# A change to a kernel

A Trainium2 kernel in Tile. Each change is traced through the code before it is run; then its result is given, and at the end why.

## The inputs

From the reference program:

~~~python
D_MODEL = 1024
BATCH = 1
SEQ = 256
DEPTH = 2
CHUNK = 64
Q_BLOCK = 128
D_MIX = D_MODEL
D_FF = 2816
CONV_K = 4
EPS = 1e-6
ROPE_THETA = 10000.0
GDN_HEADS = 4
GDN_DK = 64
GDN_DV = 64
GDN_QK_W = GDN_HEADS * GDN_DK
GDN_W = GDN_HEADS * GDN_DV
DIFF_HEADS = 4
DIFF_DH = 32
DIFF_DV = 2 * DIFF_DH
DIFF_QK_W = 2 * DIFF_HEADS * DIFF_DH
DIFF_W = DIFF_HEADS * DIFF_DV
SSD_HEADS = 4
SSD_P = 64
SSD_N = 128
SSD_G = 2
SSD_W = SSD_HEADS * SSD_P
MLSTM_HEADS = 4
MLSTM_DH = 64
MLSTM_W = MLSTM_HEADS * MLSTM_DH
IN_SPLITS = (GDN_QK_W, GDN_QK_W, GDN_W, GDN_W, GDN_HEADS, GDN_HEADS,
             DIFF_QK_W, DIFF_QK_W, DIFF_W,
             SSD_W, SSD_W + 2 * SSD_G * SSD_N, SSD_HEADS,
             MLSTM_W, MLSTM_W, MLSTM_W, MLSTM_W, MLSTM_HEADS, MLSTM_HEADS)
IN_COLS = sum(IN_SPLITS)
_first_inputs = first_inputs
_narrow_inputs = first_inputs
HEAD_DIM = 64
RET_HEADS = 4
RET_DK = 64
RET_DV = 128
DIL_HEADS = 4
SB_HEADS = 4
IN_WIDTH = sum(IN_SIZES)
BLOCK = 128
def setup_inputs(seed=0):
    out = dict(first_inputs(seed))
    for name, value in second_inputs(seed + 1).items():
        if name != "x":
            out[name + "_2"] = value
    return out
def setup_inputs(seed=0):
    import zlib
    import numpy as np
    out = dict(_drawn_inputs(seed))
    spreads = {}
    factors = {'b_ada_2': 2.992}
    for name, (base, spread) in spreads.items():
        noise = np.random.default_rng([zlib.crc32(name.encode()), seed]).standard_normal(out[name].shape)
        drawn = base * np.exp(spread * noise) if base else spread * noise
        out[name] = jnp.asarray(drawn.astype(out[name].dtype))
    for name, factor in factors.items():
        out[name] = (out[name] * factor).astype(out[name].dtype)
    return out
~~~

## The kernel

This version passes the check below. Parts that the changes do not touch are left out, as marked.

~~~python
import math
from contextlib import ExitStack
import numpy as np
import concourse.bass as bass
import concourse.tile as tile
from concourse import mybir
from concourse._compat import with_exitstack
F32 = mybir.dt.float32
F32R = mybir.dt.float32r
AF = mybir.ActivationFunctionType
ALU = mybir.AluOpType
AX = mybir.AxisListType
PSUM = bass.MemoryType.PSUM
NOSYNC = mybir.DependencyInfo(mybir.DependencyClass.NoSync, mybir.DependencyReason.DATA)
P = 128
D = 1024
S = 256
DFF = 2816
KD = D // P
# ... lines 20 to 25 left out
UNIT = 1024
NW = 6
NRAW = 4
NRL = 4
NLOC = 2
KA = 12
POOL_EVERY = 2
STAG = 6
# ... lines 34 to 36 left out
HALVES = [slice(0, 512), slice(512, 1024)]
# ... lines 38 to 40 left out
    same = (i[:, None] // 64) == (i[None, :] // 64)
# ... lines 42 to 70 left out
    ret = (f32(1.0) / (f32(10000.0) ** lin)).astype(f32)
    rope = (f32(1.0) / (f32(10000.0) ** (np.arange(0, 64, 2, dtype=f32) / f32(64)))).astype(f32)
# ... lines 73 to 79 left out
    diff = tt[None, :] - i[:, None]
# ... lines 81 to 112 left out
        (ps, pn), free = ap.ap[0], ap.ap[1:]
# ... lines 114 to 137 left out
    def op(self, eng, d, outs, ins, after=0.0):
# ... lines 139 to 155 left out
        self.eng, self.kind, self.clock = eng, kind, clock
# ... lines 157 to 175 left out
        ps = any(x.space == PSUM for x in outs + ins)
# ... lines 177 to 197 left out
class Kern:
    def __init__(self, ctx, tc, a, out, dbg=None):
        self.ctx, self.tc, self.a, self.out = ctx, tc, a, out
        self.clock = Clock()
        self.nc = Engines(tc.nc, self.clock)
        self.last_table = None
        self.done, self.local, self.table_end = [], None, 0.0
        self.nraw, self.nunit, self.ada_gen, self.ada_rate, self.ada_due = 0, 0, iter(()), 0.0, 0.0
    nbufs = {"pa": 4, "pb": 2, "pj": 2, "pg": 2, "po": 2, "tr": 2}
    def pool(self, name, bufs=1, ctx=None, **k):
        return (ctx or self.ctx).enter_context(self.tc.tile_pool(name=name, bufs=bufs, **k))
    def tl(self, pool, shape, tag, dt=F32, **k):
        t = pool.tile(list(shape), dt, tag=tag, name=tag, **k)
        self.clock.tile(t.tensor.name, tag, k.get("bufs") or self.nbufs.get(tag, 1))
        return t
# ... lines 213 to 237 left out
    def mul(self, out, a, b, eng=None):
        return self.tt(out, a, b, ALU.mult, eng)
# ... lines 240 to 248 left out
    def mm(self, out, lhsT, rhs, start=True, stop=True, **k):
        return self.nc.tensor.matmul(out, lhsT, rhs, start=start, stop=stop, **k)
    def tr(self, out, in_):
        return self.nc.tensor.transpose(out, in_, self.ident)
    def mm3(self, ps, l, r, start, stop):
        self.mm(ps, l[0], r[0], start, False)
        self.mm(ps, l[0], r[1], False, False)
        self.mm(ps, l[1], r[0], False, stop)
# ... lines 257 to 264 left out
    def unit(self, src, a, n):
        nc, w = self.nc, a * n
        where = next(self.local) if self.local else ""
        raw = self.raw()
        if where == "a":
            H, L = next(self.late)
        else:
            pool, nb = (self.lp, NLOC) if where else (self.wp, NW)
            L = self.tl(pool, [P, UNIT], "wL" + where, F32R, bufs=nb)
            H = self.tl(pool, [P, UNIT], "wH" + where, F32R, bufs=nb)
# ... lines 275 to 288 left out
    def unit_cols(self, w, spans):
        n = sum(c for _, c in spans)
        L = self.tl(self.wp, [P, UNIT], "wL", F32R, bufs=NW)
        H = self.tl(self.wp, [P, UNIT], "wH", F32R, bufs=NW)
        raw = self.raw()[:, :KD * n]
        o = 0
        for c0, c in spans:
# ... lines 296 to 302 left out
    def units(self, w, c0, n, kk, k0=0, k1=None):
        k1 = k1 or w.shape[0] // P
        return [(k, self.unit(w[k * P:(k + kk) * P, c0:c0 + n], kk, n)) for k in range(k0, k1, kk)]
# ... lines 306 to 309 left out
    def split_T(self, src, dst, nb, trp):
        for g in range(0, nb, 4):
            m = min(4, nb - g)
            p = self.tl(trp, [P, 512], "tr")
            for j in range(m):
                self.tr(p[:, j * P:(j + 1) * P], src[:, (g + j) * P:(g + j + 1) * P])
            pv = p[:, :m * P].rearrange("p (a n) -> p a n", a=m)
            H, L = dst[0][:, g:g + m], dst[1][:, g:g + m]
            self.nc.scalar.copy(H, pv)
            self.sub(L, pv, H.bitcast(F32))
    def tslice(self, hl, t):
        return hl[0][:, :, t * P:(t + 1) * P], hl[1][:, :, t * P:(t + 1) * P]
# ... lines 322 to 341 left out
    def half_T(self, h, t, n, trp):
        hl = self.tslice(self.hT, t)
# ... lines 344 to 361 left out
    def post_ln(self, t, acc, r, trp):
        V, x = self.nc.vector, self.x[t]
# ... lines 364 to 389 left out
    def ffn(self, wg, wu, wd, rows, tail, nrl=NRL):
        nc = self.nc
        with ExitStack() as ctx:
            big = self.pool("ffn", 1, ctx, reuse_waits="tile")
            pa = self.pool("pa", 4, ctx, space=PSUM, reuse_waits="tile")
            pb = self.pool("pb", 2, ctx, space=PSUM, reuse_waits="tile")
# ... lines 396 to 404 left out
            def act(k, n=1, tk=slice(0, S)):
                return [(aA[:, i, k:k + n, tk] if k < KA else aB[:, i, k - KA:k - KA + n, tk]) for i in range(2)]
            hH, hL = self.hT
            us = [self.units(w, 0, 512, 2) for w in (wg, wu)]
            for t in range(2):
                tk = slice(t * P, (t + 1) * P)
# ... lines 411 to 422 left out
            for c0 in range(512, DFF, 512):
                n = min(512, DFF - c0)
                nb = n // P
                sgs = []
                for m, w in enumerate((wg, wu)):
# ... lines 428 to 431 left out
                    for j, q in enumerate(ps):
# ... lines 433 to 436 left out
                        else:
                            sg, b = sgs[j], c0 // P + 2 * j
                            self.mul(sg, sg, q)
                            sv = sg.rearrange("p (a n) -> p a n", a=2)
                            H, L = act(b, 2)
                            nc.scalar.copy(H, sv)
                            self.sub(L, sv, H.bitcast(F32))
            acc = [[self.tl(pb, [P, 512], "pb") for _ in range(2)], [self.tl(pa, [P, 512], "pa") for _ in range(2)]]
# ... lines 445 to 451 left out
    def down(self, w, acc, lT, tail, stagger):
        K = w.shape[0] // P
        order = list(range(K))
# ... lines 455 to 465 left out
        us = []
# ... lines 467 to 474 left out
    def ada_pieces(self):
        nc, last = self.nc, None
        for l in range(LAYERS):
            for j in range(18):
                c0 = j * 512
                acc = self.tl(self.adap, [P, 512], "aacc")
                for k0 in range(0, KD, 2):
                    rv = self.raw().rearrange("p (a n) -> p a n", a=2)
# ... lines 483 to 494 left out
                H, L = (self.tl(self.adap, [P, 512], n, F32R) for n in ("aaH", "aaL"))
# ... lines 496 to 500 left out
    def ada_row(self, l, j, H, L):
        nc, c0, m = self.nc, j * 512, j // 2
        row = self.tl(self.adap, [1, 512], "arow", bufs=1)
        nc.sync.dma_start(row, self.a["b_ada_2"][l:l + 1, c0:c0 + 512])
        ps = self.tl(self.trp, [P, 512], "tr")
# ... lines 506 to 531 left out
    def proj_tok(self, hl, us, t, ps, n0, n):
        tk = slice(t * P, (t + 1) * P)
        for k0, (H, L) in us:
            for kk in range(H.shape[1]):
                k = k0 + kk
                self.mm3(ps, (hl[0][:, k, tk], hl[1][:, k, tk]), (H[:, kk, n0:n0 + n], L[:, kk, n0:n0 + n]),
                         k == 0, k == KD - 1)
    def proj_ch(self, hl, us, pss, b0=0):
        for k0, (H, L) in us:
            for i, ps in enumerate(pss):
                for b in range(2):
                    self.ws3(ps, b, H, L, slice(b0 + (2 * i + b) * P, b0 + (2 * i + b + 1) * P), k0)
# ... lines 544 to 546 left out
        self.act(e, e, AF.Exp, scale=-1.0)
        self.act(e, e, AF.Ln, bias=1.0)
        self.stt(out, x, 0.0, e, ALU.max, ALU.add)
    def conv(self, u, c, col, blocks, nblk=6, tmp=None):
        G = self.nc.gpsimd
# ... lines 552 to 561 left out
    def rope(self, o, x, cos, sin, tmp):
        b4 = lambda ap: ap.unsqueeze(1).unsqueeze(1).to_broadcast(list(x.shape))
        self.mul(o, x, b4(cos))
        self.mul(tmp, x, b4(sin))
        self.sub(o[:, :, 0], o[:, :, 0], tmp[:, :, 1])
        self.add(o[:, :, 1], o[:, :, 1], tmp[:, :, 0])
# ... lines 568 to 580 left out
    def flag(self, name, lat=0.0):
        self.flags[name] = max(self.clock.end, self.clock.pe) + lat
    def weave(self, fill, gens):
        ck = self.clock
        todo = [[*(g if isinstance(g, tuple) else (g, MARGIN)), 0.0] for g in gens]
        while todo or fill:
# ... lines 587 to 590 left out
            if i is not None:
                v = next(todo[i][0], None)
                if v is None:
# ... lines 594 to 596 left out
                continue
            v = next(fill, None) if fill else None
            if v is None:
                fill = None
            if not v and todo:
                assert fill or min(when) < math.inf, [c for _, _, c in todo]
                ck.pe = max(ck.pe, min([t for t in late if t < math.inf] or [ck.pe + 0.5]))
    def stream(self, jobs):
        us, nxt, held = {}, 0, 0
        for i, (n, _, steps) in enumerate(jobs):
            while nxt < len(jobs) and held + jobs[nxt][0] <= NW:
                held += jobs[nxt][0]
                us[nxt] = jobs[nxt][1]()
                nxt += 1
# ... lines 611 to 647 stand in the diff
            def steps(us):
                pss = [J() for _ in range(n // 256)]
                for k0, (H, L) in us:
                    for kk in range(0, H.shape[1], 2):
                        for i, ps in enumerate(pss):
                            for b in range(2):
                                c = slice((2 * i + b) * P, (2 * i + b + 1) * P)
                                self.ws3(ps, b, H[:, kk:kk + 2], L[:, kk:kk + 2], c, k0 + kk)
                            yield
                for i, ps in enumerate(pss):
                    evac(i, ps.rearrange("p (a n) -> p a n", a=2))
            return n // 128, lambda: self.units(w, c0, n, 1024 // n), steps
        def tok(c0, n, evac, after=None):
            def steps(us, ts=(0, 1)):
                for t in ts:
                    tk = slice(t * P, (t + 1) * P)
                    ps = J()
                    for k0, (H, L) in us:
                        while after and after not in self.flags:
                            yield False
                        for kk in range(H.shape[1]):
                            k = k0 + kk
                            self.mm3(ps[:, :n], (hl[0][:, k, tk], hl[1][:, k, tk]), (H[:, kk], L[:, kk]),
                                     k == 0, k == KD - 1)
                            if kk % 2 or n == 512:
                                yield
                    evac(t, ps[:, :n])
            return n // 128, lambda: self.units(w, c0, n, 1024 // n), steps
        return ch, tok
    def mixer1(self, l, rows, tail):
        nc = self.nc
        V, A, G = nc.vector, nc.scalar, nc.gpsimd
        w = self.a["w_in"][l]
        with ExitStack() as ctx:
            m = self.pool("mix1", 1, ctx, reuse_waits="tile")
            po = self.pool("po", 2, ctx, space=PSUM, reuse_waits="tile")
            pg = self.pool("pg", 2, ctx, space=PSUM, reuse_waits="tile")
            pj = self.pool("pj", 2, ctx, space=PSUM, reuse_waits="tile")
            trp = self.trp
            tl = lambda shape, tag, bufs=1: self.tl(m, shape, tag, bufs=bufs)
            J = lambda: self.tl(pj, [P, 512], "pj")
            GP = lambda: self.tl(pg, [P, 512], "pg")
# ... lines 690 to 696 stand in the diff
                def evac(i, ps):
                    if name not in T:
                        T[name] = tl([P, 6, S + 3], "upad")
                        G.memset(T[name][:, :, 0:3], 0.0)
                    b = 2 * (b0 + i)
                    A.copy(T[name][:, b:b + 2, 3:], ps)
                    self.flag(f"{name}{b0 + i}")
                return evac
            def small_units():
                return self.unit_cols(w, [(1024, 8), (2824, 4), (3852, 8)])
            def small(u):
                H, L = u
                hH, hL = self.hT
                ps = J()
                for k in range(KD):
                    self.mm3(ps[0:20, 0:S], (H[:, k], L[:, k]), (hH[:, k], hL[:, k]), k == 0, k == KD - 1)
# ... lines 713 to 721 left out
            def small_T():
                yield "smT"
                ps = self.tl(trp, [P, 512], "tr")
                for t in range(2):
                    nc.tensor.transpose(ps[:, t * 20:t * 20 + 20], T["smT"][:, t * P:(t + 1) * P], self.ident[0:20, 0:20])
                T["sm"] = tl([P, 2, 20], "sm")
                V.tensor_copy(T["sm"].rearrange("p t c -> p (t c)"), ps[:, 0:40])
                self.flag("small")
# ... lines 730 to 735 left out
            def keep(name, tag, eng):
                def evac(t, ps):
                    T[name, t] = tl([P, 256], tag, 2)
                    (A.copy if eng is A else V.tensor_copy)(T[name, t], ps)
                    self.flag(f"{name}{t}")
                return evac
# ... lines 742 to 749 left out
            def mv(t, ps):
                v1 = T["mv", t] = tl([P, 4, 65], "mv", 2)
                G.memset(v1[:, :, 64:65], 1.0)
                A.copy(v1[:, :, 0:64], r4(ps))
                self.flag(f"mv{t}")
            def ggate(t, ps):
                self.act(T["zg", t][:, 256:512], ps, AF.Silu)
                self.flag(f"gg{t}")
            def zgate(t, ps):
                g = T["zg", t] = tl([P, 512], "rope", 2)
                self.act(g[:, 0:256], ps, AF.Silu)
                self.flag(f"zg{t}")
            def ogate(t, ps):
                o = T["og", t] = tl([P, 256], "dv", 2)
                self.act(o, ps, AF.Exp, scale=-1.0)
                self.act(o, o, AF.Ln, bias=1.0)
                self.act(o, o, AF.Exp, scale=-1.0)
                self.flag(f"og{t}")
            qk, dv = tok(1032, 512, ropes), tok(1544, 256, keep("dv", "dv", V))
            def attn(us):
# ... lines 770 to 823 stand in the diff
        nc = self.nc
        V, A, G = nc.vector, nc.scalar, nc.gpsimd
        sp = self.sp1[l]
        f2 = lambda ap: ap.rearrange("p t h -> p (t h)")
        tl = lambda shape, tag, bufs=1: self.tl(m, shape, tag, bufs=bufs)
        half = [slice(0, 64), slice(64, 128)]
        E = {}
        def main():
# ... lines 832 to 839 left out
            self.act(beta, sml[:, :, 0:4], AF.Exp, scale=-1.0)
# ... lines 841 to 899 left out
            for hb in range(2):
                ps, hp = GP(), half[hb]
                for x in range(4):
                    t, hh = x // 2, x % 2
                    for q in range(2):
                        tok = slice(t * P + q * 64, t * P + q * 64 + 64)
# ... lines 906 to 925 left out
            for t in range(2):
# ... lines 927 to 942 left out
                for i in (2 * t, 2 * t + 1):
                    q = half[i % 2]
                    tok = slice(i * 64, i * 64 + 64)
# ... lines 946 to 980 left out
        def inverse(t):
# ... lines 982 to 990 left out
            for lv in range(6):
# ... lines 992 to 1001 left out
                if lv < 5:
                    for q in half:
                        V.transpose(N[q, js], T_[q, js])
                    yield 1
            self.flag(f"ginv{t}")
        def end():
            for t in range(2):
                yield f"gscan{t}"
                o = E["o", t]
                self.head_norm(m, o, 4, 64, None, o, "gn", V if t else G)
                self.mul(r4(o), r4(o), self.bm(sp["gdn_norm_g"], 4))
                yield 0.0
# ... lines 1014 to 1020 stand in the diff
        V, A, G = nc.vector, nc.scalar, nc.gpsimd
        sp = self.sp1[l]
        tl = lambda shape, tag, bufs=1: self.tl(m, shape, tag, bufs=bufs)
        sc = 32 ** -0.5
        qkT = tl([P, 4, S], "mqk")
        for t in range(2):
            yield f"rope{t}"
            ps = self.tl(trp, [P, 512], "tr")
            for i in range(4):
                self.tr(ps[:, i * P:(i + 1) * P], T["rope", t][:, i * P:(i + 1) * P])
            A.copy(qkT[:, :, t * P:(t + 1) * P], ps.rearrange("p (a n) -> p a n", a=4))
        for t in range(2):
            n = (t + 1) * P
            pT = tl([P, 4, 2, P], "oC")
            for j in range(2):
                e = tl([P, 4, S], "oA", 2)
                mx, rs = tl([P, 4], "dmx", 2), tl([P, 4], "drs", 2)
                for r in range(0, 4, 2):
                    yield 1.0
                    pss = [OP(), OP()]
# ... lines 1041 to 1053 left out
                rv = rs.rearrange("p (h two) -> p h two", two=2)
# ... lines 1055 to 1060 left out
                ps = self.tl(trp, [P, 512], "tr")
                for h in range(2):
                    for s in range(t + 1):
                        i = h * (t + 1) + s
                        self.tr(ps[:, i * P:(i + 1) * P], e[:, 2 * h, s * P:(s + 1) * P])
                A.copy(pT[:, 2 * j:2 * j + 2, 0:t + 1],
                       ps[:, :2 * n].rearrange("p (a s n) -> p a s n", a=2, s=t + 1))
            self.flag(f"diff{t}")
            yield 0.8
            ps = OP()
            for h in range(4):
                for s in range(t + 1):
                    self.mm(ps[:, h * 64:h * 64 + 64], pT[:, h, s], T["dv", s][:, h * 64:h * 64 + 64], s == 0, s == t)
            o = tl([P, 256], "ho", 8)
# ... lines 1075 to 1081 stand in the diff
        V, A, G = nc.vector, nc.scalar, nc.gpsimd
        sp = self.sp1[l]
        f2 = lambda ap: ap.rearrange("p t h -> p (t h)")
        tl = lambda shape, tag, bufs=1: self.tl(m, shape, tag, bufs=bufs)
        yield "small"
# ... lines 1087 to 1091 left out
        ps = OP()
# ... lines 1093 to 1095 left out
        A.copy(ac[:, 0:12], ps[:, 0:12])
        self.sub(ac[:, 12:16], ac[:, 8:12], ac[:, 0:4])
        yield "su2"
        c = tl([P, 6, S], "oB")
# ... lines 1100 to 1121 left out
        for g in range(2):
# ... lines 1123 to 1126 left out
            hs = slice(2 * g, 2 * g + 2)
# ... lines 1128 to 1132 left out
        ps = self.tl(trp, [P, 512], "tr")
        for i in range(4):
            self.tr(ps[:, i * P:(i + 1) * P], c[:, i % 2, (i // 2) * P:(i // 2 + 1) * P])
        r8 = lambda ap: ap.rearrange("p (h c) -> p h c", h=8)
        self.mul(r8(xd.rearrange("p t c -> p (t c)")), r8(ps), self.bc(f2(dt), 64))
        for t in range(2):
            self.mul(r4(xs[:, t]), r4(ps[:, t * 256:t * 256 + 256]), self.bc(sp["ssd_d"], 64))
        yield 2.0
        pss = []
        for t in range(2):
            ps = OP()
            for h in range(4):
                o = ps[:, h * 64:h * 64 + 64]
                hc = slice(h * 64, h * 64 + 64)
# ... lines 1147 to 1151 left out
            y = tl([P, 256], "ho", 8)
            self.add(y, xs[:, t], ps[:, 0:256])
            pss.append(y)
        self.flag("ssd")
        for t, y in enumerate(pss):
# ... lines 1157 to 1163 stand in the diff
        sp = self.sp1[l]
        f2 = lambda ap: ap.rearrange("p t h -> p (t h)")
        tl = lambda shape, tag, bufs=1: self.tl(m, shape, tag, bufs=bufs)
        yield "small"
        li, lf, y = tl([P, 2, 4], "mli"), tl([P, 2, 4], "mlf"), tl([P, 2, 4], "my")
# ... lines 1169 to 1174 left out
        ps = OP()
# ... lines 1176 to 1178 left out
        A.copy(B, ps[:, 0:12])
# ... lines 1180 to 1218 left out
        self.act(en, en, AF.Exp, scale=-1.0)
# ... lines 1220 to 1222 left out
        qk, v1 = T["mqk"], [T["mv", t] for t in range(2)] if ("mv", 1) in T else None
# ... lines 1224 to 1241 left out
        hs = []
        for t in range(2):
            yield 0.5
            ps = OP()
# ... lines 1246 to 1254 left out
            A.activation(dn, pv[:, :, 64], AF.Abs)
            self.tt(dn, dn, en[:, t], ALU.max)
            V.reciprocal(dn, dn)
            h_ = tl([P, 256], "ho", 8)
            self.mul(r4(h_), pv[:, :, 0:64], self.bc(dn, 64))
            hs.append(h_)
        self.flag("mlstm")
        for t, h_ in enumerate(hs):
# ... lines 1263 to 1269 stand in the diff
        self.const = self.pool("const")
        self.wp = self.pool("wp")
        self.sm = self.pool("sm")
        self.sc = self.pool("sc")
        self.adap = self.pool("adap")
        self.x = [self.tl(self.const, [P, D], f"x{t}") for t in range(2)]
        self.con0 = self.tl(self.const, [P, C0_ARR.shape[1]], "con0")
# ... lines 1277 to 1280 left out
        V.tensor_copy(self.onesr, self.c1("ones")[:, 0:1])
# ... lines 1282 to 1286 left out
        G.memset(self.mhalf, -0.5)
        G.memset(self.eps, EPS)
        G.memset(self.nln8, -math.log(8.0))
        self.hT = [self.tl(self.const, [P, KD, S], f"hT{i}", F32R) for i in range(2)]
        self.trp = self.pool("ptr", 2, space=PSUM, reuse_waits="tile")
        self.mods = self.tc.dram_tile([LAYERS, 9 * D], F32, name="mods")
    def setup1(self):
        nc, a, V = self.nc, self.a, self.nc.vector
# ... lines 1295 to 1328 left out
    def block1(self, stop=99, ada=True):
        a = self.a
        with ExitStack() as ctx:
# ... lines 1332 to 1341 left out
            for (what, l), nxt in list(zip(steps, pres))[:stop]:
                r = {}
                def rows():
                    if not self.sp1:
                        self.setup1()
                        self.ada_rate = ADA_RATE
                    r["post"] = self.rowb(a[what + "_post_g"][l])
                    if nxt is not None:
                        r["pre"] = self.rowb(nxt)
                    else:
                        r["sc"], r["sh"] = (self.mod_row(0, q, self.phase) for q in (1, 0))
                def tail(t, acc, trp):
                    self.post_rms(t, acc, r["post"], 1.0 if what == "mix" else 0.5)
                    if nxt is not None:
                        yield from self.pre_rms(t, r["pre"], trp)
                    else:
                        yield from self.modulate(t, self.x[t], r["sc"], r["sh"], trp)
# ... lines 1359 to 1364 left out
    def c2(self, k):
        o, n = C2_OFF[k]
        return self.con2[:, o:o + n]
    def block2(self, stop=99):
        a = self.a
        with ExitStack() as ctx:
            cp = self.pool("con2p", 1, ctx)
            self.rows = self.pool("rows2", 5, ctx)
            self.con2 = self.tl(cp, [P, C2_ARR.shape[1]], "con2")
            self.nc.scalar.dma_start(self.con2, a["con2"])
            self.ada_rate = ADA_RATE
            steps = [(w, l, j) for l in range(LAYERS) for j, w in enumerate(("ffn1", "mix", "ffn2"))]
            for (what, l, j), nxt in list(zip(steps, steps[1:] + [None]))[:stop]:
                r = {}
                def rows():
                    r["g"] = self.mod_row(l, 3 * j + 2)
                    r["gain"], r["bias"] = (self.rowb(a[n][l, j]) for n in ("ln_gain_2", "ln_bias_2"))
                    if nxt is not None:
                        r["scale"], r["shift"] = (self.mod_row(nxt[1], 3 * nxt[2] + q) for q in (1, 0))
                        b = self.tl(self.sc, [P, D], "h")
                        self.mul(b, r["bias"], r["scale"], self.nc.gpsimd)
                        self.add(r["shift"], r["shift"], b, self.nc.gpsimd)
                        self.mul(r["scale"], r["scale"], r["gain"], self.nc.gpsimd)
                def tail(t, acc, trp):
                    yield from self.post_ln(t, acc, r, trp)
                if what == "mix":
# ... lines 1391 to 1474 stand in the diff
            for hb in range(2):
                hp = slice(hb * 64, hb * 64 + 64)
                ps = PP()
# ... lines 1478 to 1499 stand in the diff
                V.bn_stats(st[:, h], ps[:, h * P:(h + 1) * P])
                V.bn_aggr(mv[:, h], st[:, h])
            rs = tl([P, 4], "rrs", 2)
            self.ts(rs, mv[:, :, 1], 1.0, 1e-6, ALU.mult, ALU.add)
            self.pow_rs(rs, rs)
# ... lines 1505 to 1524 stand in the diff
                hp = slice(hb * 64, hb * 64 + 64)
                ps = OP()
                for hh in range(2):
                    self.mm(ps[:, hh * n:(hh + 1) * n], qk[hp, hh, t * P:(t + 1) * P], qk[hp, 2 + hh, 0:n])
                self.stt(self.par(e, hb)[:, :, 0:n], ps[:, :2 * n].rearrange("p (h s) -> p h s", h=2), 0.125,
                         self.bm(lm, 2), ALU.mult, ALU.add)
            V.tensor_reduce(mx, e[:, :, 0:n], AX.X, ALU.max)
            self.ts(mx, mx, -1.0, None, ALU.mult)
# ... lines 1533 to 1558 stand in the diff
            e, z = self.par(sp[s], hb), self.par(zs[s], hb)
            A.activation(e, ps, AF.Abs)
            self.act(e, e, AF.Exp, scale=-1.0)
# ... lines 1562 to 1571 stand in the diff
                ps = GP()
                self.mm(r4(ps), self.c2("stri"), sp[s][:, :, ts], True, s == t)
# ... lines 1574 to 1589 stand in the diff
         ("ssd_norm_g", 256), ("mlstm_norm_g", 256), ("diff_lam_q1", 32), ("diff_lam_k1", 32),
         ("diff_lam_q2", 32), ("diff_lam_k2", 32)]
COLS = 116
def small_arrays(v):
    col = lambda k: np.asarray(v[k]).reshape(-1, P)
    return {"small": np.concatenate([np.asarray(v[k]) for k, _ in SMALL], 1),
            "cols": np.concatenate([col(k) for k in ("gdn_conv_w", "ssd_conv_w", "ssd_conv_b", "c_2")]).T}
_INS = [
    "x", "ffn1_pre_g", "ffn1_w_gate", "ffn1_w_up", "ffn1_w_down", "ffn1_post_g", "mix_pre_g", "w_in", "w_out",
    "mix_post_g", "ffn2_pre_g", "ffn2_w_gate", "ffn2_w_up", "ffn2_w_down", "ffn2_post_g", "w_ada_2", "b_ada_2",
    "ln_gain_2", "ln_bias_2", "ffn1_w_gate_2", "ffn1_w_up_2", "ffn1_w_down_2", "w_in_2", "w_out_2",
# ... lines 1601 to 1603 left out
def kernel_body(ctx: ExitStack, tc: tile.TileContext, a: dict, out: bass.AP):
    k = Kern(ctx, tc, a, out)
# ... lines 1606 to 1626 left out
~~~

## The check

Each version is built for the chip and then run in the instruction-level simulator with its race detector on. The run must end, and the outputs must be finite and agree with the reference within bounds. A version can fail by a data race, a semaphore race, a deadlock, NaN or inf, wrong values, a read of memory that it has not written, or a refusal by the build. The simulator fills memory that was never written with NaN and refuses most reads of bytes that still belong to an earlier tile. Tile gives a tile its slot at its first write; tiles of one tag take their slots in the order in which the code first writes them, while other ready work may be reordered; a deadlock over slots is found when the kernel is built.

## Change 1, to the kernel above

~~~diff
--- before.py
+++ after.py
@@ -611,37 +611,64 @@
             for v in steps(us.pop(i)) if steps else ():
                 yield v is None
             held -= n
-    def out_steps(self, w, us, acc_of, ready, order, n):
-        acc = {}
-        left = [[k for k in order] for _ in range(2)]
-        while left[0] or left[1]:
-            hit = False
-            for t in range(2):
-                if t == 0 and not all(n in self.flags for n in ("diff", "ssd", "mlstm")):
+    def mix(self, jobs, gens, wo, order, room, acc_of, users, rows, tail):
+        us, oT, acc, left = {}, {}, {}, [list(order) for _ in range(2)]
+        def unit(k):
+            us[k] = self.unit(wo[k * P:(k + 1) * P, :], 1, D)
+        def ahead(ks):
+            return len(ks), lambda: [unit(k) for k in ks], None
+        def fill():
+            yield from self.stream(jobs + [ahead(order[i:i + 2]) for i in range(0, NW - 1, 2)])
+            rows()
+            while left[0] or left[1]:
+                hit = False
+                for t in range(2):
+                    if t == 0 and not all(n in self.flags for n in users):
+                        continue
+                    free = len(us) < NW or not any(list(us)[-NW] in q for q in left)
+                    k = next((k for k in left[t] if (k in us or free)
+                              and self.flags.get(f"o{k}{t}", math.inf) <= self.clock.pe), None)
+                    if k is None:
+                        continue
+                    if t not in acc:
+                        acc[t] = acc_of(t)
+                    if k not in us:
+                        unit(k)
+                    H, L = us[k]
+                    for c in range(2):
+                        cs = HALVES[c]
+                        o = oT[k & ~1][:, :, k & 1, t * P:(t + 1) * P]
+                        self.mm3(acc[t][c], (o[:, 0], o[:, 1]), (H[:, 0, cs], L[:, 0, cs]),
+                                 len(left[t]) == KD, len(left[t]) == 1)
+                    left[t].remove(k)
+                    if not left[t]:
+                        self.flag(f"acc{t}done")
+                    hit = True
+                    break
+                yield hit
+        def outs():
+            n = 0
+            while n < KD:
+                e = next((e for e in self.done if e[3] <= self.clock.pe), None)
+                if e is None:
+                    self.flags.pop("out", None)
+                    yield (min(d[3] for d in self.done),) if self.done else "out"
                     continue
-                free = len(us) < NW or not any(list(us)[-NW] in q for q in left)
-                k = next((k for k in left[t] if (k in us or free)
-                          and self.flags.get(f"o{k}{t}", math.inf) <= self.clock.pe), None)
-                if k is None:
-                    continue
-                if t not in acc:
-                    acc[t] = acc_of(t)
-                if k not in us:
-                    us[k] = self.unit(w[k * P:(k + 1) * P, :], 1, D)
-                H, L = us[k]
-                tk = slice(t * P, (t + 1) * P)
-                for c in range(2):
-                    cs = HALVES[c]
-                    o = self.oT[k & ~1][:, :, k & 1, tk]
-                    self.mm3(acc[t][c], (o[:, 0], o[:, 1]), (H[:, 0, cs], L[:, 0, cs]),
-                             len(left[t]) == n, len(left[t]) == 1)
-                left[t].remove(k)
-                if not left[t]:
-                    self.acc = acc
-                    self.flag(f"acc{t}done")
-                hit = True
-                break
-            yield hit
+                self.done.remove(e)
+                o, k0, t, _ = e
+                if k0 not in oT:
+                    oT[k0] = room(k0)
+                ot = oT[k0][:, :, :, t * P:(t + 1) * P]
+                self.split_T(o, (ot[:, 0], ot[:, 1]), 2, self.trp)
+                for k in (k0, k0 + 1):
+                    self.flag(f"o{k}{t}")
+                n += 1
+                yield (0.0,)
+        def tails(t):
+            yield f"acc{t}done"
+            yield from tail(t, acc[t], self.trp)
+        with self.tc.manual_schedule(engines={mybir.EngineType.PE}):
+            self.weave(fill(), [outs(), tails(0), tails(1)] + gens)
     def proj_jobs(self, w, J):
         hl = self.hT
         def ch(c0, n, evac):
@@ -690,7 +717,7 @@
             OP = lambda: self.tl(po, [P, 512], "po")
             r4 = lambda ap: ap.rearrange("p (h c) -> p h c", h=4)
             r8 = lambda ap: ap.rearrange("p (h c) -> p h c", h=8)
-            self.flags, self.done, self.oT = {}, [], {}
+            self.flags, self.done = {}, []
             ch, tok = self.proj_jobs(w, J)
             T = {}
             def padded(name, b0, n):
@@ -770,54 +797,18 @@
                 for t in range(2):
                     yield from qk[2](us[:4], (t,))
                     yield from dv[2](us[4:], (t,))
-            wo = self.a["w_out"][l]
-            wus = {}
-            def ahead(ks):
-                def make():
-                    for k in ks:
-                        wus[k] = self.unit(wo[k * P:(k + 1) * P, :], 1, D)
-                return len(ks), make, None
             jobs = [(6, lambda: qk[1]() + dv[1](), attn),
                     ch(512, 256, padded("gu", 2, 1)), ch(0, 512, padded("gu", 0, 2)), (1, small_units, small),
                     ch(2056, 512, padded("su", 0, 2)), ch(2568, 256, padded("su", 2, 1)),
                     ch(2828, 512, mqk), tok(3340, 256, mv),
-                    tok(3596, 256, ogate, "diff"), tok(1800, 256, zgate), tok(768, 256, ggate),
-                    ahead((2, 3)), ahead((4, 5))] + ([ahead((6, 7))] if NW >= 6 else []) + ([ahead((0, 1))] if NW >= 8 else [])
-            def fill():
-                yield from self.stream(jobs)
-                self.flag("proj")
-                rows()
-                yield from self.out_steps(wo, wus, lambda t: [J(), J()] if t == 1 else [OP(), OP()],
-                                          None, (2, 3, 4, 5, 6, 7, 0, 1), KD)
-            def outs():
-                n = 0
-                while n < 8:
-                    e = next((e for e in self.done if e[3] <= self.clock.pe), None)
-                    if e is None:
-                        self.flags.pop("out", None)
-                        yield (min(d[3] for d in self.done),) if self.done else "out"
-                        continue
-                    self.done.remove(e)
-                    o, k0, t, _ = e
-                    if k0 not in self.oT:
-                        tag, nb = {0: ("oA", 2), 2: ("oA", 2), 4: ("oC", 1), 6: ("mD0", 1)}[k0]
-                        self.oT[k0] = self.tl(m, [P, 2, 2, S], tag, F32R, bufs=nb)
-                    ot = self.oT[k0][:, :, :, t * P:(t + 1) * P]
-                    self.split_T(o, (ot[:, 0], ot[:, 1]), 2, trp)
-                    for k in (k0, k0 + 1):
-                        self.flag(f"o{k}{t}")
-                    n += 1
-                    yield (0.0,)
-            def tails(t):
-                yield f"acc{t}done"
-                yield from tail(t, self.acc[t], trp)
-            gens = [outs(), tails(0), tails(1), small_T()]
-            gens += self.gdn(l, m, GP, trp, T, r4, r8)
+                    tok(3596, 256, ogate, "diff"), tok(1800, 256, zgate), tok(768, 256, ggate)]
+            gens = [small_T()] + self.gdn(l, m, GP, trp, T, r4, r8)
             gens += [self.diff(l, m, OP, trp, T, r4), self.ssd(l, m, OP, trp, T, r4), self.mlstm(l, m, OP, trp, T, r4)]
-            t0 = self.clock.pe
-            with self.tc.manual_schedule(engines={mybir.EngineType.PE}):
-                self.weave(fill(), gens)
-    def out_T(self, o, k0, t, lat):
+            room = {0: ("oA", 2), 2: ("oA", 2), 4: ("oC", 1), 6: ("mD0", 1)}
+            self.mix(jobs, gens, self.a["w_out"][l], (2, 3, 4, 5, 6, 7, 0, 1),
+                     lambda k: self.tl(m, [P, 2, 2, S], room[k][0], F32R, bufs=room[k][1]),
+                     lambda t: [J(), J()] if t else [OP(), OP()], ("diff", "ssd", "mlstm"), rows, tail)
+    def out_T(self, o, k0, t):
         self.done.append((o, k0, t, max(self.clock.end, self.clock.pe)))
         self.flag("out")
     def gdn(self, l, m, GP, trp, T, r4, r8):
@@ -1014,7 +1005,7 @@
             for t in range(2):
                 yield f"gg{t}"
                 self.mul(E["o", t], E["o", t], T["zg", t][:, 256:512])
-                self.out_T(E["o", t], 0, t, 0.5)
+                self.out_T(E["o", t], 0, t)
         return [(g, MARGIN_G) for g in (main(), inverse(0), inverse(1))] + [end()]
     def diff(self, l, m, OP, trp, T, r4):
         nc = self.nc
@@ -1075,7 +1066,7 @@
             A.copy(o, ps[:, 0:256])
             self.head_norm(m, o, 4, 64, None, o, "dn")
             self.mul(r4(o), r4(o), self.bm(sp["diff_norm_g"], 4), G)
-            self.out_T(o, 2, t, 3.8)
+            self.out_T(o, 2, t)
         self.flag("diff")
     def ssd(self, l, m, OP, trp, T, r4):
         nc = self.nc
@@ -1157,7 +1148,7 @@
             yield f"zg{t}"
             self.mul(y, y, T["zg", t][:, 0:256])
             self.head_norm(m, y, 2, 128, sp["ssd_norm_g"], y, "sn")
-            self.out_T(y, 4, t, 3.8)
+            self.out_T(y, 4, t)
     def mlstm(self, l, m, OP, trp, T, r4):
         nc = self.nc
         V, A, G = nc.vector, nc.scalar, nc.gpsimd
@@ -1263,7 +1254,7 @@
             yield f"og{t}"
             self.mul(h_, h_, T["og", t])
             self.head_norm(m, h_, 4, 64, sp["mlstm_norm_g"], h_, "mn")
-            self.out_T(h_, 6, t, 4.0)
+            self.out_T(h_, 6, t)
     def setup(self):
         nc, a = self.nc, self.a
         V, A, G = nc.vector, nc.scalar, nc.gpsimd
@@ -1391,84 +1382,62 @@
                     self.mixer2(l, rows, tail)
                 else:
                     self.ffn(a[what + "_w_gate_2"][l], a[what + "_w_up_2"][l], a[what + "_w_down_2"][l], rows, tail, NRL - 2)
-    def out_T2(self, o, k0, t, trp):
-        self.done.append((o, k0, t, trp))
-    def out_T_now(self):
-        for o, k0, t, trp in self.done:
-            hl = self.tslice(self.hT, t)
-            n = o.shape[1] // P
-            self.split_T(o, (hl[0][:, k0:k0 + n], hl[1][:, k0:k0 + n]), n, trp)
-        self.done = []
     def mixer2(self, l, rows, tail):
-        nc = self.nc
-        V, A, G = nc.vector, nc.scalar, nc.gpsimd
+        V, A = self.nc.vector, self.nc.scalar
         w = self.a["w_in_2"][l]
-        hl = self.hT
         r4 = lambda ap: ap.rearrange("p (h c) -> p h c", h=4)
         with ExitStack() as ctx:
             m = self.pool("mix2", 1, ctx, reuse_waits="tile")
+            po = self.pool("po", 2, ctx, space=PSUM, reuse_waits="tile")
+            pg = self.pool("pg", 2, ctx, space=PSUM, reuse_waits="tile")
             pj = self.pool("pj", 2, ctx, space=PSUM, reuse_waits="tile")
-            pg = self.pool("pg", 2, ctx, space=PSUM, reuse_waits="tile")
-            po = self.pool("po", 2, ctx, space=PSUM, reuse_waits="tile")
-            trp = self.trp
             J = lambda: self.tl(pj, [P, 512], "pj")
             GP = lambda: self.tl(pg, [P, 512], "pg")
             OP = lambda: self.tl(po, [P, 512], "po")
             tl = lambda shape, tag, bufs=1: self.tl(m, shape, tag, bufs=bufs)
-            def roped(c0, cs, sn):
-                us = self.units(w, c0, 512, 2)
-                qkT = tl([P, 4, S], "qkT", 2)
+            self.flags, self.done = {}, []
+            ch, tok = self.proj_jobs(w, J)
+            T = {}
+            def roped(name):
+                cs, sn = self.c2(name + "cos"), self.c2(name + "sin")
+                def evac(t, ps):
+                    v = lambda ap: ap.rearrange("p (h two c) -> p h two c", h=8, two=2)
+                    ro = T[name, t] = tl([P, 512], "rope", 2)
+                    self.rope(v(ro), v(ps), cs[:, t * 32:t * 32 + 32], sn[:, t * 32:t * 32 + 32],
+                              tl([P, 8, 2, 32], "ropet"))
+                    self.flag(f"{name}{t}")
+                return evac
+            def keep(name, n, func=None):
+                def evac(t, ps):
+                    T[name, t] = tl([P, n], name, 2)
+                    if func:
+                        self.act(T[name, t], ps, func)
+                    else:
+                        A.copy(T[name, t], ps)
+                    self.flag(f"{name}{t}")
+                return evac
+            def stick_qk(i, ps):
+                if i == 0:
+                    T["sT"] = tl([P, 4, S], "sT")
+                A.activation(T["sT"][:, 2 * i:2 * i + 2], ps, AF.Copy, scale=1.0 if i else 0.125)
+                self.flag(f"sT{i}")
+            qk, dv = tok(1536, 512, roped("o")), tok(2048, 256, keep("dv", 256))
+            def attn(us):
                 for t in range(2):
-                    ps = J()
-                    self.proj_tok(hl, us, t, ps, 0, 512)
-                    x = ps.rearrange("p (h two c) -> p h two c", h=8, two=2)
-                    ro = tl([P, 8, 2, 32], "rope", 2)
-                    self.rope(ro, x, self.c2(cs)[:, t * 32:t * 32 + 32], self.c2(sn)[:, t * 32:t * 32 + 32],
-                              tl([P, 8, 2, 32], "ropet"))
-                    rf = ro.rearrange("p h two c -> p (h two c)")
-                    pt = self.tl(trp, [P, 512], "tr")
-                    for i in range(4):
-                        self.tr(pt[:, i * P:(i + 1) * P], rf[:, i * P:(i + 1) * P])
-                    A.copy(qkT[:, :, t * P:(t + 1) * P], pt.rearrange("p (a n) -> p a n", a=4))
-                return qkT
-            rT = roped(0, "rcos", "rsin")
-            rv = [tl([P, 512], "rv", 2) for _ in range(2)]
-            us = self.units(w, 512, 512, 2)
-            for t in range(2):
-                ps = J()
-                self.proj_tok(hl, us, t, ps, 0, 512)
-                A.copy(rv[t], ps)
-            rg = [tl([P, 512], "rg", 2) for _ in range(2)]
-            us = self.units(w, 1024, 512, 2)
-            for t in range(2):
-                ps = J()
-                self.proj_tok(hl, us, t, ps, 0, 512)
-                self.act(rg[t], ps, AF.Silu)
-            self.retention(l, m, OP, trp, rT, rv, rg, r4)
-            rows()
-            dT = roped(1536, "ocos", "osin")
-            dsv = [tl([P, 512], "dsv", 2) for _ in range(2)]
-            u1, u2 = self.units(w, 2048, 256, 4), self.units(w, 2816, 256, 4)
-            for t in range(2):
-                ps = J()
-                self.proj_tok(hl, u1, t, ps[:, :256], 0, 256)
-                A.copy(dsv[t][:, :256], ps[:, :256])
-                ps = J()
-                self.proj_tok(hl, u2, t, ps[:, :256], 0, 256)
-                V.tensor_copy(dsv[t][:, 256:], ps[:, :256])
-            self.dilated(l, m, OP, trp, dT, dsv, r4)
-            sT = tl([P, 4, S], "sT")
-            us = self.units(w, 2304, 512, 2)
-            pss = [J(), J()]
-            self.proj_ch(hl, us, pss)
-            A.activation(sT[:, 0:2], pss[0].rearrange("p (a n) -> p a n", a=2), AF.Copy, scale=0.125)
-            A.copy(sT[:, 2:4], pss[1].rearrange("p (a n) -> p a n", a=2))
-            self.out_T_now()
-            self.stick(l, m, GP, trp, sT, dsv, r4)
-            self.out_T_now()
-            acc = [[J(), J()], [OP(), OP()]]
-            hk = lambda k, n, tk: [h[:, k:k + n, tk] for h in hl]
-            self.down(self.a["w_out_2"][l], acc, hk, lambda t: tail(t, acc[t], trp), KD if NW >= KD else STAG)
+                    yield from qk[2](us[:4], (t,))
+                    yield from dv[2](us[4:], (t,))
+            jobs = [(6, lambda: qk[1]() + dv[1](), attn), ch(2304, 512, stick_qk), tok(2816, 256, keep("sv", 256)),
+                    tok(0, 512, roped("r")), tok(512, 512, keep("rv", 512)), tok(1024, 512, keep("rg", 512, AF.Silu))]
+            gens = [self.dilated(m, OP, T, r4), self.stick(m, GP, T, r4), self.retention(m, OP, T, r4)]
+            room = {0: ("oE", 2), 2: ("oE", 2), 4: ("oT", 1), 6: ("sT", 1)}
+            self.mix(jobs, gens, self.a["w_out_2"][l], (4, 5, 6, 7, 0, 1, 2, 3),
+                     lambda k: self.tl(m, [P, 2, 2, S], room[k][0], F32R, bufs=room[k][1]),
+                     lambda t: [J(), J()] if t else [OP(), OP()], ("ret", "dil"), rows, tail)
+    def rope_T(self, T, q, name, t):
+        ps = self.tl(self.trp, [P, 512], "tr")
+        for i in range(4):
+            self.tr(ps[:, i * P:(i + 1) * P], T[name, t][:, i * P:(i + 1) * P])
+        self.nc.scalar.copy(q[:, :, t * P:(t + 1) * P], ps.rearrange("p (a n) -> p a n", a=4))
     def scores_T(self, PP, qk, each):
         for s in range(2):
             n = S - s * P
@@ -1478,22 +1447,30 @@
                 for hh in range(2):
                     self.mm(ps[:, hh * n:(hh + 1) * n], qk[hp, 2 + hh, s * P:(s + 1) * P], qk[hp, hh, s * P:S])
                 each(s, hb, ps[:, :2 * n].rearrange("p (h s) -> p h s", h=2))
+                yield 0.0
     @staticmethod
     def par(ap, hb):
         return ap.rearrange("p (hh hp) s -> p hh hp s", hp=2)[:, :, hb]
-    def retention(self, l, m, OP, trp, qk, rv, rg, r4):
-        V, A, G = self.nc.vector, self.nc.scalar, self.nc.gpsimd
+    def retention(self, m, OP, T, r4):
+        V = self.nc.vector
         tl = lambda shape, tag, bufs=1: self.tl(m, shape, tag, bufs=bufs)
+        qk = tl([P, 4, S], "qkT", 2)
+        for t in range(2):
+            yield f"r{t}"
+            self.rope_T(T, qk, "r", t)
+        yield 0.0
         DD = tl([P, 4 * S + 4 * P], "oA")
         pr = [r4(DD[:, :4 * S]), r4(DD[:, 4 * S:])]
         dec = r4(self.c2("rdec"))
         def each(s, hb, ps):
             self.mul(self.par(pr[s], hb), ps, self.par(dec, hb)[:, :, 0:S - s * P])
-        self.scores_T(OP, qk, each)
+        yield from self.scores_T(OP, qk, each)
+        hs = []
         for t in range(2):
+            yield f"rv{t}"
             ps = OP()
             for h in range(4):
-                self.av(ps[:, h * P:(h + 1) * P], pr, h, t, [rv[s][:, h * P:(h + 1) * P] for s in range(2)])
+                self.av(ps[:, h * P:(h + 1) * P], pr, h, t, [T["rv", s][:, h * P:(h + 1) * P] for s in range(t + 1)])
             o = tl([P, 512], "ro", 2)
             mv, st = tl([P, 4, 2], "rmv", 2), tl([P, 4, 6], "rst", 2)
             for h in range(4):
@@ -1505,20 +1482,30 @@
             for h in range(4):
                 hc = slice(h * P, (h + 1) * P)
                 self.ts(o[:, hc], ps[:, hc], mv[:, h, 0:1], rs[:, h:h + 1], ALU.subtract, ALU.mult)
-            self.mul(o, o, rg[t])
-            self.out_T2(o, 0, t, trp)
+            hs.append(o)
+        self.flag("ret")
+        for t, o in enumerate(hs):
+            yield f"rg{t}"
+            for k in range(0, 4, 2):
+                c = slice(k * P, (k + 2) * P)
+                self.mul(o[:, c], o[:, c], T["rg", t][:, c])
+                self.out_T(o[:, c], k, t)
     def av(self, o, pr, h, t, v):
         if t == 0:
             self.mm(o, pr[0][:, h, 0:P], v[0])
         else:
             self.mm(o, pr[0][:, h, P:S], v[0], True, False)
             self.mm(o, pr[1][:, h], v[1], False, True)
-    def dilated(self, l, m, OP, trp, qk, dsv, r4):
-        V, A, G = self.nc.vector, self.nc.scalar, self.nc.gpsimd
+    def dilated(self, m, OP, T, r4):
+        V, A = self.nc.vector, self.nc.scalar
         tl = lambda shape, tag, bufs=1: self.tl(m, shape, tag, bufs=bufs)
+        qk = tl([P, 4, S], "qkT", 2)
         for t in range(2):
+            yield f"o{t}"
+            self.rope_T(T, qk, "o", t)
+            yield 0.0
             n = (t + 1) * P
-            e = tl([P, 4, S], "oA")
+            e = tl([P, 4, S], "oE", 2)
             mx, rs = tl([P, 4], "dmx", 2), tl([P, 4], "drs", 2)
             lm = self.c2("dmul")[:, S - n:S]
             for hb in range(2):
@@ -1533,26 +1520,31 @@
             for h in range(4):
                 self.act(e[:, h, 0:n], e[:, h, 0:n], AF.Exp, bias=mx[:, h:h + 1], accum_out=rs[:, h:h + 1])
             V.reciprocal(rs, rs)
+            yield 0.0
             pT = tl([P, 4, 2, P], "oC")
             hn = 2 if t else 4
             for h0 in range(0, 4, hn):
-                ps = self.tl(trp, [P, 512], "tr")
+                ps = self.tl(self.trp, [P, 512], "tr")
                 for j in range(hn):
                     for s in range(t + 1):
                         i = j * (t + 1) + s
                         self.tr(ps[:, i * P:(i + 1) * P], e[:, h0 + j, s * P:(s + 1) * P])
                 A.copy(pT[:, h0:h0 + hn, 0:t + 1], ps.rearrange("p (a s n) -> p a s n", a=hn, s=t + 1))
+                yield 0.0
+            yield f"dv{t}"
             ps = OP()
             for h in range(4):
                 for s in range(t + 1):
-                    self.mm(ps[:, h * 64:h * 64 + 64], pT[:, h, s], dsv[s][:, h * 64:h * 64 + 64], s == 0, s == t)
+                    self.mm(ps[:, h * 64:h * 64 + 64], pT[:, h, s], T["dv", s][:, h * 64:h * 64 + 64], s == 0, s == t)
             o = tl([P, 256], "ho", 4)
             self.mul(r4(o), r4(ps[:, :256]), self.bc(rs, 64))
-            self.out_T2(o, 4, t, trp)
-    def stick(self, l, m, GP, trp, qk, dsv, r4):
+            self.out_T(o, 4, t)
+        self.flag("dil")
+    def stick(self, m, GP, T, r4):
         V, A, G = self.nc.vector, self.nc.scalar, self.nc.gpsimd
         tl = lambda shape, tag, bufs=1: self.tl(m, shape, tag, bufs=bufs)
-        sp_, zs_ = tl([P, 4 * S + 4 * P], "oA"), tl([P, 4 * S + 4 * P], "oD")
+        yield "sT1"
+        sp_, zs_ = tl([P, 4 * S + 4 * P], "oB"), tl([P, 4 * S + 4 * P], "oD")
         sp = [r4(sp_[:, :4 * S]), r4(sp_[:, 4 * S:])]
         zs = [r4(zs_[:, :4 * S]), r4(zs_[:, 4 * S:])]
         def each(s, hb, ps):
@@ -1562,10 +1554,11 @@
             self.act(e, e, AF.Ln, bias=1.0)
             self.stt(e, ps, 0.0, e, ALU.max, ALU.add)
             self.sub(z, ps, e)
-        self.scores_T(GP, qk, each)
+        yield from self.scores_T(GP, T["sT"], each)
         mk = self.bm(self.c2("mlt"), 4)
         for s in range(2):
             self.mul(sp[s][:, :, 0:P], sp[s][:, :, 0:P], mk, G if s else V)
+        yield 0.0
         for s in range(2):
             for t in range(s, 2):
                 ts = slice((t - s) * P, (t - s + 1) * P)
@@ -1574,16 +1567,20 @@
                 if s != t:
                     self.mm(r4(ps), self.c2("nones"), sp[1], False, True)
                 self.add(zs[s][:, :, ts], zs[s][:, :, ts], r4(ps))
+                yield 0.0
         for s in range(2):
             self.act(zs[s], zs[s], AF.Exp)
             self.mul(zs[s][:, :, 0:P], zs[s][:, :, 0:P], mk, G if s else V)
+        yield "sv1"
+        yield 0.0
         for t in range(2):
             ps = GP()
             for h in range(4):
-                self.av(ps[:, h * 64:h * 64 + 64], zs, h, t, [dsv[s][:, 256 + h * 64:256 + h * 64 + 64] for s in range(2)])
+                self.av(ps[:, h * 64:h * 64 + 64], zs, h, t, [T["sv", s][:, h * 64:h * 64 + 64] for s in range(t + 1)])
             o = tl([P, 256], "ho", 4)
             V.tensor_copy(o, ps[:, :256])
-            self.out_T2(o, 6, t, trp)
+            self.out_T(o, 6, t)
+            yield 0.0
 NROW = 2
 SMALL = [("gdn_a_log", 4), ("gdn_dt_bias", 4), ("ssd_a_log", 4), ("ssd_dt_bias", 4), ("ssd_d", 4),
          ("mlstm_i_bias", 4), ("mlstm_f_bias", 4), ("gdn_norm_g", 64), ("diff_norm_g", 64),
~~~

### Trace

1. The diff in order:
   - `out_steps` becomes `mix`, which holds fill, outs, tails and the PE manual schedule for both mixers. It touches `wL`/`wH`, the acc banks and the `o{k}{t}` flags.
   - `mixer1` drops `self.oT`, `ahead`, `fill`, `outs`, `tails` and the flag `proj`. It passes order (2..7,0,1) and room oA, oA, oC, mD0.
   - `out_T` and its four callers lose `lat`.
   - `mixer2` is rebuilt on `stream` and `weave`. The `dsv` tag splits into `dv` and `sv`, and outputs leave `hT` for `oE` (2), `oT` (1) and `sT` (1).
   - `retention`, `dilated` and `stick` become generators. `e` moves from `oA` to `oE`, and stick's first array moves to `oB`.

2. Does `mixer1` keep its weight prefetch? `range(0, NW - 1, 2)` with NW = 6 gives i = 0, 2, 4, so the pairs are (2,3), (4,5), (6,7), the same three as before. `len(left[t]) == KD` is 8 on the first k (start) and `== 1` on the last (stop). `ahead` runs inside `stream` with `steps` None, and its lambda fills `us[k]`. Closed. Removing `self.flag("proj")` matters only if some generator yields `"proj"`. No printed one does, and several generator lines are left out.

3. Count the outputs. `outs` loops until n = KD = 8. Mixer1 has gdn 2, diff 2, ssd 2, mlstm 2. In mixer2, dilated calls `out_T(o, 4, t)` twice, stick `(o, 6, t)` twice, and retention `(o[:, c], k, t)` for k = 0, 2 and t = 0, 1, which is 4. The total is 8. Retention's slice is 256 wide and `split_T(..., 2, ...)` reads columns 0..255 of it. The flags are o0..o7 for each t. Exact.

4. Projection columns: o 1536..2047, dv 2048..2303, stick q/k 2304..2815, sv 2816..3071, r 0..511, rv 512..1023, rg 1024..1535. These match the old offsets. `attn` takes `us[:4]`: 512 columns at kk = 2 give four units. The 256-column dv units at kk = 4 give two, so six in all, which equals NW. `stick_qk(0)` scales q by 0.125 into rows 0:2 and i = 1 copies k into 2:4, with flag `sT1` last. `stick` waits on `sT1`. Every byte of sT is written before its first read.

5. Which data does each new reader need? Dilated t=0 reads q and k in columns 0:128 only, which `rope_T(..., "o", 0)` filled; t=1 fills 128:256 first. Retention waits on `r0` and `r1` before its scores. `T["rv", s] for s in range(t + 1)` at t=0 gives one entry, and `av` uses only `v[0]` there. At t=1 both exist after `rv1`. Stick yields `sv1` before its av. Dilated yields `dv{t}`. No name is read early.

6. PSUM banks: po 2, pg 2, pj 2, tr 2 make 8. Can an accumulator starve a generator? t=1 takes two `pj` tiles, and `fill` reaches that only after `yield from self.stream(...)`, when the last J user has evacuated. t=0 takes two `po` tiles only when `ret` and `dil` are set. `ret` follows the last OP read in retention, and `dil` follows the last in dilated. Stick uses `pg` alone. Each OP or GP tile is read in full before its generator yields, so no bank is held across a foreign request. Each acc half has its own bank, so one half's start cannot clear the other's bits (the Trainium skill's PSUM page ties the clearing to the bank). Closed.

7. Weight slots with order (4,5,6,7,0,1,2,3): t=1 may use six units. For k=2, `free` needs `list(us)[-6]` = 4 absent from both lists, hence t=0 served for k=4. That needs `ret` and `dil`, neither of which waits on acc. The order advances; for k=3 the oldest of six is 5, by the same rule.

8. Could a slot cycle form on `oE`? First writes are e0, e1, then oT for k0 = 0 and 2. The cycle would need retention to hand over its outputs for k0 = 0 and 2 before dilated allocates e1, since oT[0] is not released before the t=0 accumulation, which waits on `dil`. Retention's inputs are the last three jobs (`r`, `rv`, `rg`), dilated's the first, and dilated is ahead in `gens`. Between `dv1` and `rv1` lie four full weight blocks of matmuls, far longer than the remaining softmax of 128 or 256 columns. The order e0, e1, oT, oT is the traced one. Tag `sT`: oT[6] is made after stick's av, so the q/k reads are earlier. `oT` has one user. `ho` has four buffers for four tiles.

9. `rope` has two slots for o0, o1, r0, r1. r1 reuses o1's slot, read by `rope_T("o", 1)`, which comes after dilated's whole t=0 pass. PE order is fixed, so a cycle needs that transpose to come after PE work that waits for r1 or for its J bank. Before such work stand the stick block (8 × 4 × 3 matmuls of 256 columns), sv, r0 and r1. Dilated t=0 is one softmax of [P,4,128]. It is first in `gens` and is resumed after its modelled time is met. The exact choice lines in `weave` are left out, so a residue remains.

10. Can `oC`, `qkT`, `oA` clash? pT uses oC twice in sequence within one generator. qkT has 2 slots for two tiles. oA now has only DD. oB and oD are each single. Fine.

11. `hT` is no longer the output store. The tail of t=1 rewrites hT once acc1 is done, after all projections have been issued. The tracked dependency orders that write behind the reads.

12. Space in mix2: qkT 8, rope 4, ropet 2, oE 8, oA 6, oB 6, oD 6, oC 4, oT 4, sT 4, rv 4, rg 4, dv 2, sv 2, ho 4, ro 4 come to 72 KiB, against about 54 before. The other pools cannot be summed from the printed lines. The FFN of the same block already holds 44 KiB of activations (2 × 22 × 256 × 4 bytes) plus 16 KiB of local weight units (`NLOC` 2, H and L), plus local raw tiles and gates. That is a similar size, so no excess shows.

13. Operand legality: Pool gets no PSUM operand; `self.mul(..., G if s else V)` acts on SBUF. `A.activation(..., AF.Copy)` reading PSUM into SBUF is legal. The `rows()` tiles number five in a pool of five, and the call moves later, before the tails that read them.

14. Weighing: counts, flags, columns and banks agree. The riskiest new access is the reuse of `oE` and `rope` slots under a fixed PE order. Job order closes it, with dilated fed first and retention last. The left-out weave lines and the space sum leave some doubt, with a deadlock or a build refusal as the ways to fail. The forecast is a pass.

Verdict before the run: it passes the check (chance of passing: 77 in 100).

### Result

The version passed the check.

## Why change 1 passed

A near version deadlocked:

~~~text
DeadlockException: Deadlock detected!
Tile row_16060 (needed by I-16061, InstDMACopy from kernel.py::164) is waiting for a slot of tag 'row' (without tag= or offset=, a tile's tag is its name) of pool 'rows2' (bufs=5); all of that tag's slots are held by row_15616, row_15618, row_15620, row_15622, row_15624.
Tile arow_15721 (needed by I-15722, InstDMACopy from kernel.py::164) is waiting for a slot of tag 'arow' (without tag= or offset=, a tile's tag is its name) of pool 'adap' (bufs=1); all of that tag's slots are held by arow_15304.
[cut]
~~~

From that version to this one:

~~~diff
--- before.py
+++ after.py
@@ -1430,5 +1430,5 @@
                     tok(0, 512, roped("r")), tok(512, 512, keep("rv", 512)), tok(1024, 512, keep("rg", 512, AF.Silu))]
             gens = [self.dilated(m, OP, T, r4), self.stick(m, GP, T, r4), self.retention(m, OP, T, r4)]
-            room = {0: ("oE", 2), 2: ("oE", 2), 4: ("oC", 1), 6: ("sT", 1)}
+            room = {0: ("oE", 2), 2: ("oE", 2), 4: ("oT", 1), 6: ("sT", 1)}
             self.mix(jobs, gens, self.a["w_out_2"][l], (4, 5, 6, 7, 0, 1, 2, 3),
                      lambda k: self.tl(m, [P, 2, 2, S], room[k][0], F32R, bufs=room[k][1]),
~~~

`dilated` writes `pT = tl([P, 4, 2, P], "oC")` once for each t. Between the two it calls `self.out_T(o, 4, t)` and yields again, so `outs()` can be woven in and can call `room(4)` before the second `pT`.

In the near version `room` sent k0 = 4 to `("oC", 1)`. The one slot then goes to the output tile before the second `pT`. That tile is released only after the matmuls of k = 4 and 5 for both t. Those for t = 1 read the transposed output of dilated t = 1, which needs the second `pT`, and t = 0 also waits for `"dil"`. That is a cycle. `4: ("oT", 1)` gives the output a tag that nothing else uses, so `pT` waits only for the earlier `pT`.

The printed message names `row` of `rows2` and `arow` of `adap`, both of which fit work held up behind that cycle. The `oC` pair is likely in the cut part. The rule comes from the stated slot behaviour (slot at first write, tag order as written) and from the code.

`mixer1` keeps `4: ("oC", 1)` safely on the printed lines. Its k0 = 4 comes from `ssd` after `yield f"zg{t}"`, and `zgate` is queued behind `tok(3596, 256, ogate, "diff")`, so both of `diff`'s `pT` tiles are already written.

On a chip. No chip run of this version is shown, and a pass in the simulator leaves that open.

The trace in hindsight. The forecast was right, but the place that mattered was only brushed. Step 8's "`oT` has one user" and step 10's "pT uses oC twice in sequence" are both true, yet neither asks what sharing that slot would do, and step 14 ranks `oE` and `rope` first.

Step 8 is false in "four full weight blocks": from `dv1` to `rv1` come 512, 256, 512 and 512 columns, three full and one half.

Step 9's "8 × 4 × 3 matmuls" rests on the left-out `ws3`, and steps 8 and 9 both estimate time over left-out `weave` lines. Step 2's `proj` rests on left-out generators. The result settles these doubts and the unfinished space sum of step 12. The sums of 72 and 54 KiB recount correctly.

To carry over. When output tiles borrow a one-buffer tag from scratch inside a generator weave, check whether the producer writes that tag again after its first output is handed over, while the borrowed tile waits for the producer's later output.
